# A change to a kernel

A Trainium2 kernel in raw Bass. Each change is traced through the code before it is run; then its result is given, and at the end why.

## The inputs

From the reference program:

~~~python
D_MODEL = 1024
BATCH = 1
SEQ = 512
DEPTH = 2
D_MIX = D_MODEL
D_CONV = D_MIX // 4
D_LRU = D_MIX // 4
D_ATTN = D_MIX // 2
CONV_KERNEL = 31
LRU_HEADS = 4
LRU_HEAD_DIM = D_LRU // LRU_HEADS
LRU_CONV = 4
LRU_C = 8.0
HEAD_DIM = 64
N_Q_HEADS = D_ATTN // HEAD_DIM
N_KV_HEADS = 2
GQA_REP = N_Q_HEADS // N_KV_HEADS
KV_DIM = N_KV_HEADS * HEAD_DIM
WINDOW = 128
BLOCK = 128
REL_BUCKETS = 32
REL_MAX_DIST = 128
D_FF = 2816
ALPHA = (2.0 * DEPTH) ** 0.25
BETA = (8.0 * DEPTH) ** -0.25
LN_EPS = 1e-5
D_IN = 2 * D_CONV + 2 * D_LRU + D_ATTN + 2 * KV_DIM
DEPTH_2 = 1
CTX_LEN = 256
GRID_W = 64
CHUNK = 128
ROWS_PER_CHUNK = CHUNK // GRID_W
EPS = 1e-6
SSD_HEAD_DIM = 64
SSD_HEADS = D_MODEL // SSD_HEAD_DIM
SSD_WIDTH = SSD_HEADS * SSD_HEAD_DIM
SSD_GROUPS = 4
SSD_STATE = 128
SSD_CONV = 3
DT_MIN = 0.001
DT_MAX = 0.1
GN = SSD_GROUPS * SSD_STATE
N_XBC = SSD_WIDTH + 2 * GN
N_SCAN = N_XBC + 2 * SSD_HEADS
MLP_WIDTH = D_MODEL
MLP_GROUP_DIM = 128
N_EXPERTS = 16
def setup_inputs(seed=0):
    out = dict(first_inputs(seed))
    for name, value in second_inputs(seed + 1).items():
        if name != "x":
            out[name + "_2"] = value
    return out
def setup_inputs(seed=0):
    import zlib
    import numpy as np
    out = dict(_drawn_inputs(seed))
    spreads = {}
    factors = {'lru_bx': 8.0, 'attn_sinks': 6.59, 'c_ctx_2': 2.76, 'd_skip_2': 8.0}
    for name, (base, spread) in spreads.items():
        noise = np.random.default_rng([zlib.crc32(name.encode()), seed]).standard_normal(out[name].shape)
        drawn = base * np.exp(spread * noise) if base else spread * noise
        out[name] = __import__('jax').numpy.asarray(drawn.astype(out[name].dtype))
    for name, factor in factors.items():
        out[name] = (out[name] * factor).astype(out[name].dtype)
    return out
~~~

## The kernel

This version passes the check below. Parts that the changes do not touch are left out, as marked.

~~~python
import concourse.bass as bass
from concourse import mybir
from contextlib import ExitStack
import numpy as np
def first_block_program(nc, d, mem):
    f32 = mybir.dt.float32
    ALU, ACT, AX = mybir.AluOpType, mybir.ActivationFunctionType, mybir.AxisListType
    ALPHA = (2.0 * 2) ** 0.25
    L, KT, FT, T = 2, 8, 22, 512
    HEADS, WIN = 8, 128
    SLOTS, HT, HK = 4, T // 2, FT // 2
    ctx = ExitStack()
    with ctx:
        arena, psum, scratch = mem["arena"], mem["psum"], mem["scratch"]
        cursor = [0]
        def place(*shape):
            size = int(np.prod(shape))
            v = arena[:, cursor[0]:cursor[0] + size]
            cursor[0] += size
            assert cursor[0] <= mem["size"], cursor[0]
            if len(shape) == 2:
                return v.rearrange("p (a b) -> p a b", b=shape[1])
            if len(shape) == 3:
                return v.rearrange("p (a b c) -> p a b c", b=shape[1], c=shape[2])
            return v
# ... lines 26 to 28 left out
        ident = place(128)
# ... lines 30 to 33 left out
        ring = [place(2048) for _ in range(SLOTS)]
        wsum_at = cursor[0]
        wsum = [place(3 * 512) for _ in range(2)]
# ... lines 37 to 57 left out
        mx, nmx, esink, esum, rsum = (place(2, HEADS) for _ in range(5))
        hid_at = cursor[0]
        hid = place(7, HK, HT)
        blocks = [place(5, HT) for _ in range(2)]
# ... lines 62 to 68 left out
        r_gate, i_gate, decay, mult = (place(2, T) for _ in range(4))
# ... lines 70 to 73 left out
        prob = [place(HEADS, 2 * WIN) for _ in range(2)]
# ... lines 75 to 180 left out
        MIX = [("a", 0), ("g", 0), ("a", 1), ("g", 1), ("xb", 0), ("xb", 1), ("k", 0), ("q", 0),
# ... lines 182 to 187 left out
        def _(sp):
# ... lines 189 to 286 left out
        def _(pool):
# ... lines 288 to 295 left out
            pool.memset(ident, 0.0)
# ... lines 297 to 300 left out
            pool.affine_select(out=ident, in_=ident, compare_op=ALU.not_equal, fill=1.0, base=0,
# ... lines 302 to 327 left out
            def sum_tiles(l, n):
                for i in range(3):
# ... lines 330 to 336 left out
                    else:
                        for k in (2 * i, 2 * i + 1):
                            pool.drain()
                            last = pool.tensor_tensor(acc, acc, rT[:, k, :], ALU.add)
                last.then_inc(acc_ready, 1)
# ... lines 342 to 359 left out
        def _(pe):
# ... lines 361 to 363 left out
            for j, k in enumerate(NORM_ORDER):
                if j >= 2:
                    pe.wait_ge(x_ready, j - 1)
                for t in range(4):
                    mm = pe.transpose(bank(6 + j % 2)[:, t * 128:(t + 1) * 128],
                                      x_tok[:, t, k * 128:(k + 1) * 128], ident)
                mm.then_inc(x_tr, 1)
            def parameters():
                pe.wait_ge(rows_in, 16 * 11)
                pe.wait_ge(more_rows, 16 * (11 * (L - 1) + 9))
                for l in range(L):
                    pe.transpose(psum[:, 4, l * 132:l * 132 + 70], rows[0:70, 2 * l, :], ident[0:70, 0:70])
                    mm = pe.transpose(psum[:, 4, l * 132 + 70:l * 132 + 132], rows[0:62, 2 * l + 1, :],
                                      ident[0:62, 0:62])
                pe.transpose(psum[:, 4, 264:376], rows[0:112, 4, :], ident[0:112, 0:112])
                mm = pe.transpose(psum[:, 4, 376:424], rows[0:48, 5, :], ident[0:48, 0:48])
# ... lines 380 to 383 left out
            def keep_clock(b, n):
                for _ in range(n):
                    pe.matmul(bank(b), onesD, row_of.rearrange("p g c -> p (g c)"), start=True, stop=True)
# ... lines 387 to 389 left out
            def norm_stats(n):
# ... lines 391 to 400 left out
                keep_clock(at + 3, 2 if n % 3 == 1 else 4)
# ... lines 402 to 410 left out
                keep_clock(2 if n % 3 == 1 else 4 - at, 1)
# ... lines 412 to 416 left out
                keep_clock(2 if n % 3 == 1 else 4 - at, 9 if n == 5 else (1, 3, 3)[n % 3])
# ... lines 418 to 429 left out
            def ada_columns():
                pe.wait_ge(ada_rows_in, 64 * 24)
                for h in range(2):
                    for g in range(4):
                        mm = pe.matmul(psum[:, set_at(3, 0) + 1, 48 * h:48 * h + 48],
                                       ada_rows[0:48, g, h * 128:h * 128 + 128], ident[0:48, 0:48],
# ... lines 436 to 438 left out
            def products(b0, wv, sv, k, right, first, last, sums_of=None, only=None):
                left = ((0, 0, wv[:, 0, k, 0, :], B11), (0, HT, wv[:, 1, k, 0, :], B21),
# ... lines 441 to 443 left out
                for i, (b, c, w, x) in enumerate(left):
# ... lines 445 to 448 left out
                    mm = pe.matmul(psum[:, b0 + b, c:c + HT], w, right(x), start=(first and c == 0),
                                   stop=last, skip_group_check=True)
                return mm
            def fine_product(b0, w, extra, x, fine, first):
                w = w.rearrange("p f (d k c) -> p f d k c", d=2, c=128)
                extra = extra.rearrange("p s (k c) -> p s k c", c=128)
                for n in range(7):
                    for k in range(2):
                        left, right = ((w[:, 0, 1, k, :], x(2 + k, 0)), (extra[:, 1, k, :], fine[:, 2, k, :]),
# ... lines 458 to 460 left out
                        mm = pe.matmul(psum[:, b0 + n // 4, n % 4 * 128:n % 4 * 128 + 128], left, right,
# ... lines 462 to 470 left out
            def fine_unit(f, i):
                at, j, m = ffn_at(f), f * 10 + i - 1, (i + 1) % 2
                b0 = set_at(f, m)
                raw, _ = raw_of(at, i)
# ... lines 475 to 568 left out
            def turn(l, n, r0):
                if r0 == 0:
                    pe.wait_ge(prob_ready, l * 4 + n + 1)
                for r in (r0, r0 + 1):
# ... lines 573 to 578 left out
                    for h in (2 * r, 2 * r + 1):
                        for half in ((0, 1) if n else (1,)):
                            c = ((h % 2) * 2 + half) * 128
                            mm = pe.transpose(psum[:, 2 + r % 2, c:c + 128],
                                              prob[n][:, h, half * 128:half * 128 + 128], ident)
# ... lines 584 to 598 left out
            def mixer(l):
                def unit(n, j0=0, j1=KT):
                    kind, _ = MIX[n]
# ... lines 602 to 695 left out
        def _(act):
# ... lines 697 to 717 left out
            for j, k in enumerate(NORM_ORDER):
                act.wait_ge(x_tr, j + 1)
                act.copy(xT[:, k, :], bank(6 + j % 2)).then_inc(x_ready, 1)
# ... lines 721 to 744 left out
            def ffn(f):
                at = ffn_at(f)
                def first_product(to, g, b0):
                    act.wait_ge(unit_done, g + 1)
                    act.copy(to, psum[:, b0, 0:HT]).then_inc(first_ready, 1)
                def snapshot(to, b0):
                    act.copy(snaps[:, to, :], psum[:, b0:b0 + 2, :].rearrange("p b c -> p (b c)")[:, 0:896])\
                       .then_inc(snap_done, 1)
                def silu(i):
# ... lines 754 to 757 left out
                    gate, _ = gate_up(i)
# ... lines 759 to 762 left out
                for i in range(1, UP):
                    j, b0 = f * 10 + i - 1, set_at(f, (i + 1) % 2)
                    gate, up = gate_up(i)
                    if i == 1:
                        act.wait_ge(prod_done, 4 * j + 1)
                        act.copy(p5_of(i), bank(b0 + 3)).then_inc(snap_done, 1)
                        act.wait_ge(prod_done, 4 * j + 2)
                        snapshot(gate, b0)
                    else:
# ... lines 772 to 774 left out
                        act.copy(p5_of(i), bank(b0 + 3)).then_inc(snap_done, 1)
# ... lines 776 to 791 left out
                for q in range(4):
                    if q == 3:
                        early_squares(n)
                    else:
                        for j in (2 * q, 2 * q + 1):
# ... lines 797 to 800 left out
                            act.copy(ada_part, psum[:, b, 0:256]).then_inc(ada_out, 1)
                    first_product(blocks[q % 2][:, 4, :], at + 2 * UP + 4 * q + 3, set_at(f, q % 2))
                norm(n, f % 2 * 16)
            def exps(l, n):
                act.wait_ge(max_ready, l * 4 + n + 1)
                first = 0 if n else WIN
                for h in range(HEADS):
                    p = prob[n][:, h, first:]
                    act.activation(p, p, ACT.Exp, bias=nmx[:, n % 2, h:h + 1],
                                   accum_out=esum[:, n % 2, h:h + 1])
                act.activation(esink[:, n % 2, :], esink[:, n % 2, :], ACT.Exp).then_inc(exp_ready, 1)
            def copies(l, n):
                for r in range(4):
# ... lines 814 to 816 left out
                    act.copy(probT[:, 2 * r:2 * r + 2, first:, :], src[:, :, first:, :])\
                       .then_inc(pt_ready, 1)
            def output(l, n):
                act.wait_ge(o_done, l * 4 + n + 1)
                act.copy(yT[:, 4:8, n * 128:(n + 1) * 128],
                         psum[:, 1, :].rearrange("p (j q) -> p j q", q=128)).then_inc(o_used, 1)
            def mixer(l):
# ... lines 824 to 844 left out
                for t in range(2):
                    last = act.activation(i_gate[:, t, :], bank(6 + t), ACT.Sigmoid, bias=col(BX + t))
                last.then_inc(gates_ready, 1)
                put(9)
                act.drain()
                for t in range(2):
                    act.activation(decay[:, t, :], r_gate[:, t, :], ACT.Exp, scale=col(C8 + t))
                    last = act.activation(mult[:, t, :], r_gate[:, t, :], ACT.Tanh, scale=col(NC8 + t))
                last.then_inc(decay_ready, 1)
# ... lines 854 to 889 left out
        def _(dve):
# ... lines 891 to 1010 left out
            def coarse_first(at, i):
                raw, _ = raw_of(at, i)
# ... lines 1013 to 1016 left out
            def coarse_second(at, i):
                raw, _ = raw_of(at, i)
                dve.tensor_tensor(s2, s1, raw[:, 0, 0], ALU.subtract)
            def coarse_third(at, i):
                raw, _ = raw_of(at, i)
                dve.tensor_tensor(s4_of(i), raw[:, 0, 1], s2, ALU.subtract)
            def fine_sums(at, i, which):
                _, base = raw_of(at, i)
# ... lines 1025 to 1162 left out
            def taps(out, pad, n, w, bias, first=0, end=None):
                for c in range(first, n if end is None else end):
                    for t in range(2):
                        src = pad[:, t, c:c + T]
                        if c == 0:
                            last = dve.tensor_scalar(out[:, t, :], src, col(w + t), col(bias + t),
                                                     ALU.mult, ALU.add)
                        else:
                            last = dve.scalar_tensor_tensor(out=out[:, t, :], in0=src,
# ... lines 1172 to 1175 left out
                return last
# ... lines 1177 to 1283 left out
def second_mixer_program(nc, d, mem):
    f32 = mybir.dt.float32
    ALU, ACT, AX = mybir.AluOpType, mybir.ActivationFunctionType, mybir.AxisListType
    KT, T, C = 8, 512, 256
    NT, NC, CH = 4, 2, 128
# ... lines 1289 to 1292 left out
    with ctx:
        arena, psum = mem["arena"], mem["psum"]
        cursor = [0]
        def place(*shape):
            size = int(np.prod(shape))
            v = arena[:, cursor[0]:cursor[0] + size]
            cursor[0] += size
            assert cursor[0] <= mem["size"], cursor[0]
            if len(shape) == 2:
                return v.rearrange("p (a b) -> p a b", b=shape[1])
            if len(shape) == 3:
                return v.rearrange("p (a b c) -> p a b c", b=shape[1], c=shape[2])
            return v
# ... lines 1306 to 1308 left out
        ident = place(128)
        mod = place(49, 2)[:, 1:, :]
        params = place(160)
        ring = [place(2048) for _ in range(2)]
# ... lines 1313 to 1320 left out
        dt, dta, dt_y, dt_z, dt_q, dt_s = (place(6, 32) for _ in range(6))
# ... lines 1322 to 1341 left out
        state = [place(NT, 1024) for _ in range(2)]
        scan_at = cursor[0]
        df, db, cf, cb = (place(2, 4, CH) for _ in range(4))
        before = arena[:, scan_at:scan_at + 4096]
# ... lines 1346 to 1368 left out
        HT = T // 2
# ... lines 1370 to 1413 left out
        def _(sp):
# ... lines 1415 to 1489 left out
        def _(pool):
# ... lines 1491 to 1532 left out
        def _(pe):
# ... lines 1534 to 1549 left out
            def keep_clock(b, n):
                for _ in range(n):
                    pe.matmul(bank(b), onesD, res[:, 0, :], start=True, stop=True)
# ... lines 1553 to 1580 left out
            def to_tokens(x, n, round0, x_count):
                pe.wait_ge(s["xbc_ready"], x_count)
                for r in range(3 * n):
# ... lines 1584 to 1586 left out
                    for q in range(4):
                        mm = pe.transpose(psum[:, 6 + r % 2, q * 128:(q + 1) * 128],
                                          x[:, 4 * part + q, c * CH:(c + 1) * CH], ident)
# ... lines 1590 to 1600 left out
            def states(k0, some, unit0=None):
                for k, (way, t, _, _) in enumerate(some, k0):
# ... lines 1603 to 1617 left out
            keep_clock(3, 1)
# ... lines 1619 to 1623 left out
            for j, b in enumerate((2, 3, 6, 7)):
                for k in (2 * j, 2 * j + 1):
                    for t in range(NC):
                        at = (k % 2) * C + t * 128
                        mm = pe.transpose(psum[:, b, at:at + 128], c_tok[:, t, k * 128:(k + 1) * 128], ident)
# ... lines 1629 to 1718 left out
            for r in range(2):
                for q in range(4):
                    mm = pe.transpose(psum[:, 2 + r, q * 128:(q + 1) * 128], ws_in[:, 4 * r + q, :], ident)
# ... lines 1722 to 1790 left out
            keep_clock(0, 5)
        @block.scalar
        def _(act):
# ... lines 1794 to 1798 left out
            def unit_copies(pair, pad, width):
                for side in range(2):
                    act.wait_ge(unit_done, pair * 2 + side + 3)
                    act.copy(pad[:, side, 1:1 + width], psum[:, side, 0:width]).then_inc(bank_free[side], 1)
# ... lines 1803 to 1819 left out
            def token_copies(n, round0):
                for r in range(3 * n):
# ... lines 1822 to 1824 left out
                    act.copy(to, bank(6 + r % 2)).then_inc(s["tr_used"], 1)
# ... lines 1826 to 1831 left out
            for j, b in enumerate((2, 3, 6, 7)):
                act.wait_ge(s["ctx_tr"], j + 1)
                act.copy(c_flat[:, j * 512:(j + 1) * 512], bank(b))
# ... lines 1835 to 1863 left out
            def decay_matrices(n):
# ... lines 1865 to 1871 left out
                for way, m, ready in ((1, db, "fb_ready"), (0, df, "ff_ready")):
                    for h in range(4):
                        at = H * way + 4 * g + h
                        last = act.activation(m[:, b, h, :], m[:, b, h, :], ACT.Exp,
                                              bias=nacum[:, c, at:at + 1])
                    last.then_inc(s[ready], 1)
# ... lines 1878 to 1886 left out
            for n in range(NT * G):
# ... lines 1888 to 1900 left out
                if n >= 14:
                    act.wait_ge(s["v_mean"], 1)
                    for t in (2 * n - 28, 2 * n - 27):
                        act.activation(sq_v, v_tok[:, t, :], ACT.Square, accum_out=v_var[:, t:t + 1])
# ... lines 1905 to 1911 left out
            for r in range(2):
                last = act.copy(ws_T[:, 4 * r:4 * r + 4, :].rearrange("p a b -> p (a b)"), bank(2 + r))
            last.then_inc(s["ws_ok"], 1)
# ... lines 1915 to 1933 left out
            for u in range(20):
                act.wait_ge(unit_done, JOINT + u + 3)
                act.copy(blocks[u % 4][:, 4, :], psum[:, 4 * (u % 2), 0:HT]).then_inc(s["first_ok"], 1)
# ... lines 1937 to 1941 left out
        def _(dve):
# ... lines 1943 to 1961 left out
            dve.tensor_reduce(same_head, ident.rearrange("p (g h) -> p h g", h=32), AX.X, ALU.add)
            dve.sem_inc(s["zero_ok"], 1)
            def scan_units(pair0, n, pad, width, tile0=0):
                for i in range(n):
                    for side in range(2):
# ... lines 1967 to 1970 left out
                        for c in (1, 2):
                            dve.drain()
                            last = dve.scalar_tensor_tensor(out=o, in0=pad[:, side, c:c + width], scalar=w[c],
                                                            in1=o, op0=ALU.mult, op1=ALU.add)
                        last.then_inc(s["conv_done"], 1)
# ... lines 1976 to 2023 left out
            def weigh(k):
                way, t, _, _ = all_steps[k]
# ... lines 2026 to 2083 left out
            def masked(n):
# ... lines 2085 to 2088 left out
                for m, at, mask in ((df, 2 + 3 * b, mask_f), (db, 3 + 3 * b, mask_b)):
                    last = dve.tensor_tensor(m[:, b, :, :], psum[:, at, :].rearrange("p (h i) -> p h i", i=CH),
                                             mask.unsqueeze(1).to_broadcast([128, 4, CH]), ALU.add)
                last.then_inc(s["tm_ready"], 1)
# ... lines 2093 to 2104 left out
            def skip(n):
# ... lines 2106 to 2108 left out
                for t in range(2):
                    k = 2 * g + t
                    last = dve.scalar_tensor_tensor(out=y[:, k, chunk], in0=xbc[:, k, chunk],
# ... lines 2112 to 2114 left out
                last.then_inc(s["y_used"], 1)
# ... lines 2116 to 2119 left out
            for n in range(NT * G):
# ... lines 2121 to 2131 left out
                if n in (12, 13):
                    for t in (2 * n - 24, 2 * n - 23):
                        last = dve.tensor_scalar(v_tok[:, t, :], v_tok[:, t, :], v_sum[:, t:t + 1], None, ALU.subtract)
                    if n == 13:
                        last.then_inc(s["v_mean"], 1)
# ... lines 2137 to 2261 left out
def experts_program(nc, d, mem):
    f32 = mybir.dt.float32
    ALU, ACT, AX = mybir.AluOpType, mybir.ActivationFunctionType, mybir.AxisListType
    KT, T, NT, E, CAP, D = 8, 512, 4, 16, 64, 1024
    PAIRS, SLOTS, UNITS = E // 2, 18, 24
    ctx = ExitStack()
    with ctx:
        arena, psum = mem["arena"], mem["psum"]
        xf_dram = nc.dram_tensor("gathered_from", (T, D), f32, kind="Internal").ap()
        slots_from = mem["slots_from"]
        cursor, limit = [0], [slots_from]
        def place(*shape):
            size = int(np.prod(shape))
            v = arena[:, cursor[0]:cursor[0] + size]
            cursor[0] += size
            assert cursor[0] <= limit[0], cursor[0]
            if len(shape) == 2:
                return v.rearrange("p (a b) -> p a b", b=shape[1])
            if len(shape) == 3:
                return v.rearrange("p (a b c) -> p a b c", b=shape[1], c=shape[2])
            return v
        res = place(KT, T)
        ident = place(128)
        mod = place(49, 2)[:, 1:, :]
        params = place(160)
        onesD, eps6 = place(128), place(1)
        nscale = place(KT)
        root = place(128)
        rstd_tok = place(NT)
        same_expert = place(32)
# ... lines 2292 to 2297 stand in the diff
        by_row = place(2, KT)
        token = place(1)
        y = place(D)
        gate_row = place(D)
        rows_at = place(2, T)
        pair_rows = place(PAIRS, 128)[0:E]
        xg_hid = place(3 * D)
        scatters = place(3, T)
        token_iota = place(T)
        cursor[0], limit[0] = slots_from + 32768, mem["size"]
        res_tok = place(NT, D)
        xg_tok = place(D)
        index = ctx.enter_context(nc.sbuf_tensor("expert_tokens", [128, 1], mybir.dt.uint32))
        def two_rows(at):
            return arena[:, at:at + 2 * D].rearrange("p (r c) -> p r c", r=2)
        def interleaved(x, k):
            return x[:, 256 * (k // 2) + k % 2:256 * (k // 2) + 256:2]
        late = (slots_from + 8192, slots_from + 16384, 0)
        ring = mem["expert_slots"] + [two_rows(at + 2 * D * i) for at in late for i in range(2)]
        squares = arena[:, late[0]:late[0] + KT * T].rearrange("p (a b) -> p a b", b=T)
        xf_tok = arena[:, late[1]:late[1] + NT * D].rearrange("p (a b) -> p a b", b=D)
        out_tok = arena[:, slots_from:slots_from + NT * D].rearrange("p (a b) -> p a b", b=D)
        final_w = ring[2][:, 0, :]
# ... lines 2321 to 2326 stand in the diff
        aff_rows, slot_rows = rows_at[0:E, 0, :], rows_at[0:E, 1, :]
# ... lines 2328 to 2334 stand in the diff
        def landed(n):
            return 16 * (n // SLOTS + 1)
        def used(n):
            return SLOTS + n + 1
        block = ctx.enter_context(nc.Block())
        @block.sync
        def _(sp):
            sp.dma_start(w_router, d["router_w_2"][0].rearrange("(k p) e -> p k e", p=128))\
              .then_inc(s["router_in"], 16)
            sp.dma_start(slot_of_part, d["slot_of_partition"]).then_inc(s["const_in"], 16)
            sp.dma_start(pair_rows, d["pair_selector"]).then_inc(s["const_in"], 16)
            def load(n):
                q, u = n // UNITS, n % UNITS
                name, j, e = ("w_gate_2", "w_up_2", "w_down_2")[u // KT], u % KT // 2, u % 2
                src = d[name][0, 2 * q + e, j * 256:(j + 1) * 256, :]
                sp.dma_start(ring[n % SLOTS], src.rearrange("(p r) c -> p r c", r=2)).then_inc(w_ready[n % SLOTS], 16)
            sp.wait_ge(s["var_done"], 1)
            load(12)
            load(13)
            sp.wait_ge(s["tok_ok"], 2 * NT)
            load(16)
            load(17)
            for t in range(NT):
                sp.wait_ge(s["xf_ok"], t + 1)
                sp.dma_start(xf_dram[t * 128:(t + 1) * 128, :], xf_tok[:, t, :]).then_inc(s["xf_out"], 16)
            sp.wait_ge(s["xf_out"], 16 * NT)
            load(14)
            load(15)
            for n in range(SLOTS, UNITS * PAIRS):
                sp.wait_ge(s["unit_used"], used(n - SLOTS))
                load(n)
            last = UNITS * PAIRS - SLOTS + (2 - UNITS * PAIRS) % SLOTS
            sp.wait_ge(s["unit_used"], used(last))
            sp.dma_start(final_w, d["final_norm_w_2"].partition_broadcast(128)).then_inc(s["final_in"], 16)
            for t in range(NT):
                sp.wait_ge(s["out_ok"], t + 1)
                sp.dma_start(d["out"][0, t * 128:(t + 1) * 128, :], out_tok[:, t, :]).then_inc(s["out_done"], 16)
            sp.wait_ge(s["out_done"], 16 * NT)
        @block.gpsimd
        def _(pool):
            pool.memset(onesD, 1.0 / 1024)
            pool.memset(w_scaled, 0.0)
            pool.memset(ones_row, 1.0)
            pool.memset(eps6, 1e-6)
# ... lines 2379 to 2388 stand in the diff
        @block.tensor
        def _(pe):
            pe.sem_inc(s["unit_used"], SLOTS)
            def to_rows(rounds):
                for r in rounds:
                    if r >= 2:
                        pe.wait_ge(s["tok_ok"], r - 1)
                    for k in range(4):
                        out = psum[:, 6 + r % 2, k * 128:(k + 1) * 128]
                        if r < 2 * NT:
                            mm = pe.transpose(out, res[:, 4 * (r % 2) + k, (r // 2) * 128:(r // 2 + 1) * 128], ident)
                        else:
                            col = mod[:, 40 + 4 * (r % 2) + k, 0:1]
                            mm = pe.matmul(out, col.to_broadcast([128, 128]), ident, start=True, stop=True)
                    mm.then_inc(s["tok_tr"], 1)
            to_rows(range(2))
            pe.wait_ge(s["consts"], 1)
            for k in range(KT):
                pe.wait_ge(s["sq_dve" if k % 2 else "sq_act"], k // 2 + 1)
                for g in range(4):
                    mm = pe.matmul(psum[32 * g:32 * g + 32, 5, 0:128], onesD[:, 0:32],
                                   squares[:, k, g * 128:g * 128 + 128], start=(k == 0), stop=(k == KT - 1))
            mm.then_inc(s["var_done"], 1)
            pe.wait_ge(s["ws_ready"], 1)
            for j in range(2):
                for g in range(4):
# ... lines 2415 to 2417 left out
            for k in range(KT):
                mm = pe.matmul(psum[:, 3, 0:E], mod[:, 24 + k, 0:1].to_broadcast([128, 128]), w_router[:, k, :],
                               start=(k == 0), stop=(k == KT - 1))
            mm.then_inc(s["shift_done"], 1)
            pe.wait_ge(s["root_ok"], 1)
            pe.transpose(psum[:, 1, 0:128], root, ident).then_inc(s["root_tr"], 1)
            pe.wait_ge(s["part_ok"], 1)
            for t in range(NT):
                mm = pe.matmul(psum[:, 4, t * E:(t + 1) * E], logit_part[:, t * 128:(t + 1) * 128],
                               same_expert[:, 0:E], start=True, stop=True)
            mm.then_inc(s["logit_done"], 1)
            to_rows(range(2, 4))
            pe.wait_ge(s["aff_ok"], 1)
            for t in range(NT):
                mm = pe.transpose(psum[0:E, 0, t * 128:(t + 1) * 128], aff[:, t, :], ident)
            mm.then_inc(s["affT_done"], 1)
            to_rows(range(4, 2 * NT + 2))
            for r in range(2):
                for h in range(2):
                    for w, x in enumerate((nscale, mod[:, 24:32, 0])):
                        mm = pe.matmul(psum[64 * h:64 * h + 64, 5, 8 * w + r:8 * w + 8:2], ident[:, r::2], x[:, h::2],
                                       start=True, stop=True, skip_group_check=True)
            mm.then_inc(s["perm_done"], 1)
            def keep_clock(n):
                for _ in range(n):
                    pe.matmul(psum[:, 3, :], onesD, ident.unsqueeze(1).to_broadcast([128, 4, 128]), start=True,
# ... lines 2444 to 2455 stand in the diff
                    if k % 4 == 3:
                        mm.then_inc(s["xg_tr"], 1)
            def both_experts(bank0, x, n, j):
                for e in range(2):
                    pe.wait_ge(w_ready[(n + e) % SLOTS], landed(n + e))
                for r in range(2):
                    k = 2 * j + r
                    for half in range(2):
                        for e in range(2):
                            mm = pe.matmul(psum[64 * e:64 * e + 64, bank0 + half, :], x[:, k, 64 * e:64 * e + 64],
                                           ring[(n + e) % SLOTS][:, r, half * 512:(half + 1) * 512],
                                           start=(k == 0), stop=(k == KT - 1))
                mm.then_inc(s["unit_used"], 2)
            def put_back(q, m, bank):
                if m < 2:
                    pe.wait_ge(s["y_free"], 2 * q + m + 1)
                t, half = m // 2, m % 2
                pe.matmul(psum[:, bank, :], scatters[:, q % 3, t * 128:(t + 1) * 128],
                          y[:, half * 512:(half + 1) * 512], start=True, stop=True)\
                  .then_inc(s["sc_done"], 1)
            def put_back_after(q, m):
                if m >= 2:
                    pe.wait_ge(s["res_ok"], 8 * q + m - 1)
                elif q:
                    pe.wait_ge(s["res_ok"], 8 * q)
# ... lines 2481 to 2491 stand in the diff
                if q:
                    for m in (4, 5):
                        put_back_after(q - 1, m)
                if q + 1 < PAIRS:
                    pe.wait_ge(s["scat_ok"], q + 2)
                for k in range(KT):
                    if k % 4 == 0:
                        pe.wait_ge(s["hid_ok"], 2 * q + k // 4 + 1)
                    mm = pe.transpose(psum[:, k // 4, (k % 4) * 128:(k % 4 + 1) * 128],
                                      interleaved(hid, k), ident)
                    if k % 4 == 3:
                        mm.then_inc(s["hT_done"], 1)
                if q:
                    for m in (6, 7):
                        put_back_after(q - 1, m)
                for j in range(KT // 2):
                    if j == 0:
                        pe.wait_ge(s["hT_act"], q + 1)
                    if j == 2:
                        pe.wait_ge(s["hT_dve"], q + 1)
                    both_experts(6, hidT, UNITS * q + 2 * KT + 2 * j, j)
# ... lines 2513 to 2522 stand in the diff
                if m >= 4:
                    pe.wait_ge(s["res_ok"], 8 * (PAIRS - 1) + m - 3)
                put_back(PAIRS - 1, m, m % 4)
        @block.scalar
        def _(act):
            for k in range(0, KT, 2):
                act.activation(squares[:, k, :], res[:, k, :], ACT.Square).then_inc(s["sq_act"], 1)
            act.wait_ge(s["consts"], 1)
            act.activation(root[:, 0:1], eps6, ACT.Sqrt)
            act.drain()
            act.wait_ge(s["var_done"], 1)
            act.activation(root, psum[:, 5, 0:128], ACT.Sqrt, bias=eps6).then_inc(s["std_ready"], 1)
            act.wait_ge(s["part_done"], 1)
            act.copy(logit_part, psum[:, 2, :]).then_inc(s["part_ok"], 1)
            def rows_out(rounds):
                for r in rounds:
                    act.wait_ge(s["tok_tr"], r + 1)
                    to = res_tok[:, r // 2, :] if r < 2 * NT else gate_row
                    act.copy(to[:, (r % 2) * 512:(r % 2 + 1) * 512], psum[:, 6 + r % 2, :]).then_inc(s["tok_ok"], 1)
            rows_out(range(2))
            act.wait_ge(s["aff_sub"], 1)
            act.activation(aff, aff, ACT.Exp).then_inc(s["aff_exp"], 1)
            rows_out(range(2, 2 * NT))
            act.wait_ge(s["rstd_ok"], 1)
            act.drain()
            for t in range(NT):
                act.activation(xf_tok[:, t, :], res_tok[:, t, :], ACT.Copy, scale=rstd_tok[:, t:t + 1])\
                   .then_inc(s["xf_ok"], 1)
# ... lines 2551 to 2556 stand in the diff
                for k in range(4):
                    last = act.activation(xg[:, k, :], psum[:, 2, k * 128:(k + 1) * 128], ACT.Identity,
                                          bias=by_row[:, 1, k:k + 1], scale=by_row[:, 0, k:k + 1])
                last.then_inc(s["xg_act"], 1)
            gathered(0)
            for q in range(PAIRS):
                act.wait_ge(s["unit_used"], used(UNITS * q + KT - 1))
                act.activation(hid, psum[:, 0:2, :].rearrange("p b c -> p (b c)"), ACT.Silu)\
                   .then_inc(s["silu_ok"], 1)
                act.wait_ge(s["hT_done"], 2 * q + 1)
                act.copy(hidT[:, 0:4, :].rearrange("p k c -> p (k c)"), psum[:, 0, :]).then_inc(s["hT_act"], 1)
                if q + 1 < PAIRS:
                    gathered(q + 1)
            act.wait_ge(s["f_one"], 1)
            act.activation(f_sq, f_rstd, ACT.Sqrt)
            act.drain()
            for t in range(NT):
                act.wait_ge(s["res_ok"], KT * (PAIRS - 1) + 2 * t + 2)
                act.activation(xf_tok[:, t, :], res_tok[:, t, :], ACT.Square, accum_out=f_sq[:, t:t + 1])
                act.drain()
                act.activation(f_rstd[:, t:t + 1], f_sq[:, t:t + 1], ACT.Sqrt, scale=1.0 / D, bias=eps6)\
                   .then_inc(s["fstd"], 1)
        @block.vector
        def _(dve):
            scale2 = mod[:, 32:40, 0:1].rearrange("p k w -> p (k w)")
            dve.scalar_tensor_tensor(out=nscale, in0=scale2, scalar=1.0, in1=params[:, 72:80],
# ... lines 2583 to 2589 left out
            dve.tensor_tensor(w_scaled[:, :, 0:E], w_router, nscale.unsqueeze(2).to_broadcast([128, KT, E]), ALU.mult)\
               .then_inc(s["ws_ready"], 1)
            dve.tensor_reduce(same_expert, ident.rearrange("p (g h) -> p h g", h=32), AX.X, ALU.add)
            dve.memset(xg_tok[:, 0:T], 1.0)
            dve.wait_ge(s["std_ready"], 1)
            dve.reciprocal(root, root)
            dve.drain()
            dve.sem_inc(s["root_ok"], 1)
            dve.wait_ge(s["root_tr"], 1)
            dve.tensor_copy(rstd_tok, psum[:, 1, 0:128].rearrange("p (g c) -> p g c", c=32)[:, :, 0])
            dve.drain()
            dve.sem_inc(s["rstd_ok"], 1)
            dve.wait_ge(s["logit_done"], 1)
            logits = psum[:, 4, 0:NT * E].rearrange("p (t e) -> p t e", e=E)
            dve.tensor_tensor(aff, logits, rstd_tok.unsqueeze(2).to_broadcast([128, NT, E]), ALU.mult)
            dve.wait_ge(s["shift_done"], 1)
            dve.drain()
            dve.tensor_tensor(aff, aff, psum[:, 3, 0:E].unsqueeze(1).to_broadcast([128, NT, E]), ALU.add)
            dve.drain()
            dve.tensor_reduce(amax, aff, AX.X, ALU.max)
            dve.drain()
            dve.tensor_tensor(aff, aff, amax.unsqueeze(2).to_broadcast([128, NT, E]), ALU.subtract)\
               .then_inc(s["aff_sub"], 1)
            dve.wait_ge(s["aff_exp"], 1)
            dve.tensor_reduce(asum, aff, AX.X, ALU.add)
            dve.drain()
            dve.reciprocal(asum, asum)
            dve.drain()
            dve.tensor_tensor(aff, aff, asum.unsqueeze(2).to_broadcast([128, NT, E]), ALU.mult)\
               .then_inc(s["aff_ok"], 1)
            dve.tensor_tensor_scan(token_iota, xg_tok[:, 0:T], xg_tok[:, 0:T], 0.0, ALU.mult, ALU.add)
# ... lines 2621 to 2633 stand in the diff
            dve.wait_ge(s["consts"], 1)
            dve.tensor_tensor_scan(pos, ones_row, taken, 0.0, ALU.mult, ALU.add)
# ... lines 2636 to 2651 stand in the diff
                dve.wait_ge(s["xg_tr"], 2 * q + 2)
                for k in range(4, KT):
                    last = dve.tensor_scalar(xg[:, k, :], psum[:, 3, (k - 4) * 128:(k - 3) * 128],
                                             by_row[:, 0, k:k + 1], by_row[:, 1, k:k + 1], ALU.mult, ALU.add)
                last.then_inc(s["xg_dve"], 1)
            def add_back(q, m, bank):
                dve.wait_ge(s["sc_done"], q * 8 + (m + 1))
                part = res_tok[:, m // 2, (m % 2) * 512:(m % 2 + 1) * 512]
                dve.tensor_tensor(part, part, psum[:, bank, :], ALU.add).then_inc(s["res_ok"], 1)
            def weigh(q):
                dve.wait_ge(s["unit_used"], used(UNITS * q + UNITS - 1))
                for h in range(2):
                    part = slice(512 * h, 512 * h + 512)
                    dve.tensor_tensor(y[:, part], psum[:, 6 + h, :], gate_row[:, part], ALU.mult)\
                       .then_inc(s["y_free"], 1)
            def pair(q):
                if q == 0:
                    dve.wait_ge(s["tok_ok"], 2 * NT + 2)
                else:
                    weigh(q - 1)
                    for m in range(4):
                        add_back(q - 1, m, 4 + m % 2)
                if q + 1 < PAIRS:
                    tokens_of(q + 1)
                dve.wait_ge(s["silu_ok"], q + 1)
                dve.wait_ge(s["unit_used"], used(UNITS * q + 2 * KT - 1))
                for h in range(2):
                    part = hid[:, h * 512:h * 512 + 512]
                    dve.tensor_tensor(part, part, psum[:, 2 + h, :], ALU.mult).then_inc(s["hid_ok"], 1)
                if q:
                    for m in (4, 5):
                        add_back(q - 1, m, 4 + m % 2)
                dve.wait_ge(s["hT_done"], 2 * q + 2)
                dve.tensor_copy(hidT[:, 4:8, :].rearrange("p k c -> p (k c)"), psum[:, 1, :]).then_inc(s["hT_dve"], 1)
                if q:
                    for m in (6, 7):
                        add_back(q - 1, m, 4 + m % 2)
                if q + 1 < PAIRS:
                    gathered(q + 1)
            def finish(t):
                dve.wait_ge(s["fstd"], t + 1)
                dve.reciprocal(f_rstd[:, t:t + 1], f_rstd[:, t:t + 1])
                dve.drain()
# ... lines 2695 to 2702 stand in the diff
            dve.wait_ge(s["final_in"], 16)
            for t in range(NT):
                for m in (2 * t, 2 * t + 1):
                    add_back(PAIRS - 1, m, m % 4)
                if t:
                    finish(t - 1)
            finish(NT - 1)
    nc.clear_and_free_semaphores(mem["expert_in"])
_INS = ("x rel_bias ln_g ln_b ffn_w_gate ffn_w_up ffn_w_down w_in conv_dw_w conv_dw_b conv_ln_g conv_ln_b "
        "lru_conv_w lru_conv_b lru_wa lru_ba lru_wx lru_bx lru_lambda attn_sinks w_out c_2 ctx_2 c_ctx_2 "
        "ada_w_2 ada_b_2 norm1_w_2 norm2_w_2 w_in_2 conv_w_2 conv_b_2 dt_bias_2 a_log_2 d_skip_2 "
        "ssd_norm_w_2 sgu_ln_w_2 sgu_ln_b_2 w_s_2 b_s_2 w_pa_2 w_pb_2 w_o_2 router_w_2 w_gate_2 w_up_2 "
        "w_down_2 final_norm_w_2").split()
def shape_constants():
    dist = 127 - np.arange(128)
    far = 16 + (np.log(np.maximum(dist, 1) / 16) / np.log(8) * 16).astype(int)
    bucket = np.where(dist < 16, dist, np.minimum(far, 31))
    onehot = (np.arange(32)[:, None] == bucket[None, :]).astype(np.float32)
    part = np.arange(128)
    selector = (np.arange(16)[:, None, None] == 2 * np.arange(8)[None, :, None] + part // 64)
    return {"bucket_onehot": onehot, "slot_iota": np.arange(64, dtype=np.float32),
            "slot_of_partition": (part % 64).astype(np.float32)[:, None],
            "pair_selector": selector.astype(np.float32)}
def build(nc, d):
    f32 = mybir.dt.float32
    size = 53000
    scratch = nc.dram_tensor("band_scratch", (8, 128, 384), f32, kind="Internal").ap()
    d["res_scratch"] = nc.dram_tensor("residual_scratch", (128, 8, 512), f32, kind="Internal").ap()
    with ExitStack() as ctx:
        mem = {"arena": ctx.enter_context(nc.sbuf_tensor("arena", [128, size], f32)),
               "psum": ctx.enter_context(nc.psum_tensor("psum", [128, 8, 512], f32)),
# ... lines 2734 to 2757 left out
~~~

## The check

Each version is built for the chip and then run in the instruction-level simulator with its race detector on. The run must end, and the outputs must be finite and agree with the reference within bounds. A version can fail by a data race, a semaphore race, a deadlock, NaN or inf, wrong values, a read of memory that it has not written, or a refusal by the build. The simulator fills memory that was never written with NaN and refuses most reads of bytes that still belong to an earlier tile.

## Change 1, to the kernel above

~~~diff
--- before.py
+++ after.py
@@ -2292,6 +2292,7 @@
         w_router = place(KT, E)
         w_scaled = place(KT, 32)
         f_sq, f_rstd = place(NT), place(NT)
+        slot_tok = place(NT, 2)
         aff = place(NT, E)
         amax, asum = place(NT), place(NT)
         slot_of_part, slot_plus = place(1), place(1)
@@ -2321,6 +2322,7 @@
         xg, hidT = (xg_hid[:, i * D:(i + 1) * D].rearrange("p (a b) -> p a b", b=128) for i in (0, 2))
         hid = xg_hid[:, D:2 * D]
         logit_part = y[:, 0:T]
+        picks = y[:, T:2 * T].rearrange("p (t e c) -> p t e c", t=NT, e=2)
         wide = xg_hid[0:E, :]
         aff_row, left, taken, pos, ones_row = (wide[:, i * T:(i + 1) * T] for i in range(5))
         top8 = wide[:, 5 * T:5 * T + 8]
@@ -2328,7 +2330,7 @@
         s = {n: mem["sem"]("e_" + n) for n in (
             "consts const_in ws_ready sq_act sq_dve router_in part_done part_ok shift_done var_done std_ready root_ok "
             "root_tr rstd_ok logit_done aff_sub aff_exp xf_ok xf_out "
-            "aff_ok affT_done slot_ok tok_tr tok_ok final_in "
+            "aff_ok affT_done aff_copied slot_ok slot_tr picks_ok tok_tr tok_ok final_in "
             "perm_done perm_ok unit_used rows_done gates_done scat_ok token_ok gather_in xg_tr xg_act xg_dve silu_ok hid_ok hT_done hT_act hT_dve "
             "y_free sc_done res_ok fstd f_one out_ok out_done").split()}
         w_ready = mem["expert_in"] + [mem["sem"](f"e_w_ready{i}") for i in range(len(mem["expert_in"]), SLOTS)]
@@ -2379,10 +2381,9 @@
             pool.drain()
             pool.sem_inc(s["consts"], 1)
             pool.wait_ge(s["xf_out"], 16 * NT)
-            for q in range(PAIRS):
-                pool.wait_ge(s["token_ok"], q + 1)
-                if q:
-                    pool.wait_ge(s["xg_tr"], 2 * q)
+            for q in range(1, PAIRS):
+                pool.wait_ge(s["token_ok"], q)
+                pool.wait_ge(s["xg_tr"], 2 * q)
                 pool.indirect_dma_start(xg_tok, None, xf_dram,
                                         bass.IndirectOffsetOnAxis(ap=index[:, 0:1], axis=0))\
                     .then_inc(s["gather_in"], 16)
@@ -2444,12 +2445,22 @@
                               stop=True)
             keep_clock(12)
             def rows_of(q):
-                pe.matmul(psum[:, 0, :], pair_rows[:, q, :], slot_rows, start=True, stop=True)\
+                b = 0 if q else 4
+                pe.matmul(psum[:, b, :], pair_rows[:, q, :], slot_rows, start=True, stop=True)\
                   .then_inc(s["rows_done"], 1)
-                pe.matmul(psum[:, 1, :], pair_rows[:, q, :], aff_rows, start=True, stop=True)\
+                pe.matmul(psum[:, b + 1, :], pair_rows[:, q, :], aff_rows, start=True, stop=True)\
                   .then_inc(s["gates_done"], 1)
+            def picked():
+                pe.wait_ge(s["picks_ok"], 1)
+                for k in range(KT):
+                    for t in range(NT):
+                        mm = pe.matmul(psum[:, 2 + k // 4, (k % 4) * 128:(k % 4 + 1) * 128],
+                                       interleaved(res_tok[:, t, :], k), picks[:, t, :, :].rearrange("p e c -> p (e c)"),
+                                       start=(t == 0), stop=(t == NT - 1))
+                    if k % 4 == 3:
+                        mm.then_inc(s["xg_tr"], 1)
             def gathered(q):
-                pe.wait_ge(s["gather_in"], 16 * q + 16)
+                pe.wait_ge(s["gather_in"], 16 * q)
                 for k in range(KT):
                     mm = pe.transpose(psum[:, 2 + k // 4, (k % 4) * 128:(k % 4 + 1) * 128],
                                       interleaved(xg_tok, k), ident)
@@ -2481,11 +2492,15 @@
                 put_back(q, m, 4 + m % 2)
             def pair(q):
                 pe.wait_ge(s["xg_act"], q + 1)
-                pe.wait_ge(s["xg_dve"], q + 1)
                 for u in range(0, 2 * KT, 2):
+                    if u == 4:
+                        pe.wait_ge(s["xg_dve"], q + 1)
                     both_experts(2 * (u // KT), xg, UNITS * q + u, u % KT // 2)
                     if q and u in (2, 4, 6, 8):
                         put_back_after(q - 1, (u - 2) // 2)
+                    if q == 0 and u == 2:
+                        pe.wait_ge(s["const_in"], 32)
+                        rows_of(0)
                     if u == 10 and q + 1 < PAIRS:
                         pe.wait_ge(s["silu_ok"], q + 1)
                         rows_of(q + 1)
@@ -2513,10 +2528,12 @@
                     if j == 2 and q + 1 < PAIRS:
                         gathered(q + 1)
             pe.wait_ge(s["slot_ok"], 1)
-            pe.wait_ge(s["const_in"], 32)
-            rows_of(0)
-            keep_clock(6)
-            gathered(0)
+            for t in range(NT):
+                mm = pe.transpose(psum[:, 6, t * E:(t + 1) * E], slot_rows[:, t * 128:(t + 1) * 128], ident[0:E, 0:E])
+            mm.then_inc(s["slot_tr"], 1)
+            keep_clock(2)
+            picked()
+            pe.wait_ge(s["aff_copied"], 1)
             for q in range(PAIRS):
                 pair(q)
             for m in range(2 * NT):
@@ -2551,6 +2568,8 @@
             rows_out(range(2 * NT, 2 * NT + 2))
             act.wait_ge(s["perm_done"], 1)
             act.copy(by_row.rearrange("p w k -> p (w k)"), psum[:, 5, 0:2 * KT]).then_inc(s["perm_ok"], 1)
+            act.wait_ge(s["affT_done"], 1)
+            act.copy(aff_rows, psum[0:E, 0, :]).then_inc(s["aff_copied"], 1)
             act.drain()
             def gathered(q):
                 act.wait_ge(s["xg_tr"], 2 * q + 1)
@@ -2621,13 +2640,12 @@
             dve.wait_ge(s["const_in"], 32)
             dve.tensor_scalar(slot_plus, slot_of_part, 1.0, None, ALU.add)
             dve.wait_ge(s["affT_done"], 1)
-            dve.tensor_copy(left, psum[0:E, 0, :])
-            dve.tensor_copy(aff_rows, psum[0:E, 0, :])
-            for _ in range(CAP // 8):
-                dve.drain()
-                dve.max(top8, left)
-                dve.drain()
-                dve.match_replace(left, top8, left, -1.0)
+            for i in range(CAP // 8):
+                rest = left if i else psum[0:E, 0, :]
+                dve.drain()
+                dve.max(top8, rest)
+                dve.drain()
+                dve.match_replace(left, top8, rest, -1.0)
             dve.drain()
             dve.tensor_scalar(taken, left, 0.0, None, ALU.is_lt)
             dve.drain()
@@ -2636,16 +2654,26 @@
             dve.drain()
             dve.tensor_tensor(slot_rows, pos, taken, ALU.mult).then_inc(s["slot_ok"], 1)
             def tokens_of(q):
-                sc = scatters[:, q % 3, :]
+                sc, b = scatters[:, q % 3, :], 0 if q else 4
                 dve.wait_ge(s["rows_done"], q + 1)
-                dve.scalar_tensor_tensor(out=xg_tok[:, 0:T], in0=psum[:, 0, :], scalar=slot_plus, in1=token_iota,
-                                         op0=ALU.is_equal, op1=ALU.mult, accum_out=token)
-                dve.drain()
-                dve.tensor_scalar(index[:, 0:1], token, -1.0, None, ALU.add).then_inc(s["token_ok"], 1)
-                dve.tensor_scalar(sc, psum[:, 0, :], slot_plus, None, ALU.is_equal)
+                if q:
+                    dve.scalar_tensor_tensor(out=xg_tok[:, 0:T], in0=psum[:, b, :], scalar=slot_plus, in1=token_iota,
+                                             op0=ALU.is_equal, op1=ALU.mult, accum_out=token)
+                    dve.drain()
+                    dve.tensor_scalar(index[:, 0:1], token, -1.0, None, ALU.add).then_inc(s["token_ok"], 1)
+                dve.tensor_scalar(sc, psum[:, b, :], slot_plus, None, ALU.is_equal)
                 dve.wait_ge(s["gates_done"], q + 1)
                 dve.drain()
-                dve.tensor_tensor(sc, sc, psum[:, 1, :], ALU.mult).then_inc(s["scat_ok"], 1)
+                dve.tensor_tensor(sc, sc, psum[:, b + 1, :], ALU.mult).then_inc(s["scat_ok"], 1)
+            def pick():
+                dve.wait_ge(s["slot_tr"], 1)
+                dve.tensor_copy(slot_tok, psum[:, 6, 0:NT * E].rearrange("p (t e) -> p t e", e=E)[:, :, 0:2])
+                dve.drain()
+                for t in range(NT):
+                    for e in range(2):
+                        last = dve.tensor_scalar(picks[:, t, e, :], token_iota[:, 0:CAP], slot_tok[:, t, e:e + 1],
+                                                 rstd_tok[:, t:t + 1], ALU.is_equal, ALU.mult)
+                last.then_inc(s["picks_ok"], 1)
             def gathered(q):
                 if q == 0:
                     dve.wait_ge(s["perm_ok"], 1)
@@ -2695,8 +2723,9 @@
                 dve.scalar_tensor_tensor(out=out_tok[:, t, :], in0=res_tok[:, t, :], scalar=f_rstd[:, t:t + 1],
                                          in1=final_w, op0=ALU.mult, op1=ALU.mult).then_inc(s["out_ok"], 1)
             dve.memset(f_rstd, 1.0).then_inc(s["f_one"], 1)
+            pick()
+            gathered(0)
             tokens_of(0)
-            gathered(0)
             for q in range(PAIRS):
                 pair(q)
             weigh(PAIRS - 1)
~~~

### Trace

1. Hunks in order.
 - `slot_tok = place(NT, 2)` adds 8 floats per partition.
 - `picks` aliases `y[:, T:2*T]`.
 - New semaphores: `aff_copied`, `slot_tr`, `picks_ok`.
 - The Pool gather loop starts at q=1 with `token_ok` >= q.
 - `rows_of(0)` moves to banks 4 and 5; `picked()` builds pair 0 in banks 2 and 3; `gather_in` is awaited at 16*q.
 - `pair` defers `xg_dve` to u=4 and calls `rows_of(0)` at u=2.
 - Before pair 0, PE transposes `slot_rows` into bank 6.
 - ACT copies bank 0 to `aff_rows`.
 - DVE takes its first `max` and `match_replace` straight from bank 0.
 - `tokens_of(0)` uses banks 4 and 5 and writes no index; `pick()` is new; `gathered(0)` now precedes `tokens_of(0)`.

2. Is there aliasing harm in `picks`? Its size is 4*2*64 = 512 floats, exactly y's upper half. `logit_part` holds 0:512. `weigh(0)` writes y only after `unit_used` for unit 23, and PE has read picks long before. This closes. `slot_tok` costs 32 bytes.

3. Are the values of pair 0 right? `token_iota` is a scan of ones, so columns 0:64 hold 1..64. `pos` is the running count of taken tokens, and `slot_rows` is that rank or 0, so `token_iota == slot_tok` marks slot c at rank c+1. The old path compared with `slot_plus`, which is the same number. The factor `rstd_tok[:, t]` replaces the scale ACT applied to `xf_tok`. The stationary `interleaved(res_tok[:, t, :], k)` is [128 tokens, 128 channels] and the moving operand is [128 tokens, 2*64], giving channel by 64e+c, the layout the transposes of `xg_tok` gave. Experts 0 and 1 are columns 0:2 of each t. Values agree.

4. Accumulation in banks 2 and 3: for each k four matmuls run t=0..3, `start` at t=0. Groups finish one after another, so clearing the bank's bits hurts no open group. `res_tok` must be complete: `to_rows` at r=9 waits `tok_ok` >= 8, so rounds 0..7 have been copied. Closed.

5. Gather counts: `tokens_of(1)` raises `token_ok` to 1; Pool at q=1 waits 1 and `xg_tr` >= 2, which `picked` supplies. PE `gathered(1)` waits 16; at q=7 it is 112, from seven gathers. The scratch write of `xg_tok` in `tokens_of(2)` follows `rows_of(2)`, which PE issues after `gathered(1)`, and matmuls complete in order. Counts hold.

6. Deadlock? DVE order is `pick`, `gathered(0)`, `tokens_of(0)`. PE issues slot transposes, `picked`, units 0 and 2, `rows_of(0)`, then waits `xg_dve` >= 1. DVE's `gathered(0)` needs only `perm_ok` and `xg_tr` 2. `tokens_of(0)` needs `rows_done` 1, issued before or around that wait. `aff_copied` comes from ACT before its own `gathered(0)`. At u=0 and 2, k is 0..3, the half ACT wrote; k=4 begins at u=4. No cycle.

7. Banks 4 and 5 for `rows_of(0)`: ACT's `by_row` read of bank 5 precedes `xg_act` on ACT, which PE awaited. DVE's logits read of bank 4 precedes `aff_ok`. The next writer is `put_back(0, 0, 4)`, behind `y_free`, which DVE raises after `tokens_of(0)`. Closed. `aff_rows` is ready by the wait on `aff_copied`.

8. Bank 6 before the slot transposes: who used it last? `to_rows` writes `psum[:, 6 + r % 2]`; round 8 goes to bank 6 and ACT reads it with `act.copy(to[...], psum[:, 6 + r % 2, :])`, raising `tok_ok` to 9. What does PE wait for after round 8? Round 9 waits `tok_ok` >= 8, which covers rounds 0..7 only. The permutation matmuls and `keep_clock(12)` wait for nothing. Then comes `slot_ok` and `pe.transpose(psum[:, 6, ...])`.

9. Does `slot_ok` carry ACT's round 8 read? DVE's chain up to it waits `const_in`, `affT_done` and `consts`. `affT_done` is raised before rounds 4 onward. `tok_ok` >= 2*NT+2 is waited by DVE only inside `pair(0)`, later. ACT meanwhile has rounds 4..7 and four 1024-wide `xf_tok` activations ahead of the round 8 copy. DVE has sixteen 512-wide passes, so that copy may well finish first, but only by timing. Before the change bank 6 was next written by `both_experts(6, ...)`, behind `xg_act`, which follows `rows_out` on ACT. That cover is absent here: a write and a read of `psum[:, 6, 0:64]` with no order.

10. Bank 0, partitions 0..15: DVE runs `dve.max(top8, rest)` and `match_replace` from it after `affT_done`; ACT runs `act.copy(aff_rows, psum[0:E, 0, :])` after `affT_done` and `perm_done`. Does anything separate them? `perm_done` comes from PE and depends on ACT's `tok_ok`, not on DVE. Nothing does. The Trainium skill's PSUM page says that two engines in one bank and quadrant at once raise a collision, reads against reads included. ACT's copy likely falls much later in time, so this is possible rather than certain. PE's later writes of bank 0 are safe after `slot_ok` and `aff_copied`.

11. Legality: `max` and `match_replace` take a single PSUM tensor input on VectorE; `picks` uses two fp32 pointer scalars; the slot transpose is [16,128] with `ident[0:E, 0:E]`. Each is fine. The picks' inputs are drained.

12. Weighing: values, counts and liveness hold. The unordered pair on bank 6 (PE write over ACT's round 8 read) is the strongest fault, and the bank 0 reads are a second. The forecast is a data race.

Verdict before the run: it fails with a data race (chance of passing: 23 in 100).

### Result

The version failed with a data race.

~~~text
PsumBankConflict: PSUM bank conflict (core 0): Activation READ(psum) and the earlier DVE READ(psum) both use PSUM bank 0, partitions 0-31, and nothing orders them: the earlier instruction is DVE instruction #2287 and engine Activation is only synchronized with DVE instructions through #2283.
Prior Instruction I-18033 : DVE MatchReplace out=[dt.float32@arena_set+9882:[[53000, 16], [1, 512]]] in=[dt.float32@arena_set+11930:[[53000, 16], [1, 8]], dt.float32@psum_set:[[4096, 16], [1, 512]]] imm_value=-1.0 
Current Instruction I-17897 : ACT TensorCopy wait:S[e_affT_done]>=1 out=[dt.float32@arena_set+7322:[[53000, 16], [1, 512]]] in=[dt.float32@psum_set:[[4096, 16], [1, 512]]]  update:S[e_aff_copied]++1
~~~

## Trying a fix

Step 10 found it: the earlier read is DVE #2287, the first MatchReplace I-18033; the current one is ACT TensorCopy I-17897, synchronized only through #2283. The copy must follow slot_ok. Steps 8 and 9's bank 6 slip needs tok_ok nine as well.

~~~diff
--- before.py
+++ after.py
@@ -2529,4 +2529,5 @@
                         gathered(q + 1)
             pe.wait_ge(s["slot_ok"], 1)
+            pe.wait_ge(s["tok_ok"], 2 * NT + 1)
             for t in range(NT):
                 mm = pe.transpose(psum[:, 6, t * E:(t + 1) * E], slot_rows[:, t * 128:(t + 1) * 128], ident[0:E, 0:E])
@@ -2570,4 +2571,5 @@
             act.copy(by_row.rearrange("p w k -> p (w k)"), psum[:, 5, 0:2 * KT]).then_inc(s["perm_ok"], 1)
             act.wait_ge(s["affT_done"], 1)
+            act.wait_ge(s["slot_ok"], 1)
             act.copy(aff_rows, psum[0:E, 0, :]).then_inc(s["aff_copied"], 1)
             act.drain()
~~~

DVE raises slot_ok after its last bank 0 read, so ACT's copy follows both reads; tok_ok at 9 puts the round 8 read before the bank 6 transposes. DVE needs nothing later from ACT to reach slot_ok, and by_row is copied before the new wait, so no cycle forms. Bank 0 stays unwritten until aff_copied. No space or count changes. The remaining risk is a hidden second fault in left-out lines or in the values. Chance of passing: 86 in 100.

The patched version passed the check.

The pass confirms that both readers of bank 0 are ordered and that the new waits close no cycle in the simulator; the patched version was not run on a chip. The `slot_ok` wait cures the fault, but gives up any overlap of ACT's copy with trips two to eight, which read `left`. By the printed code, a semaphore raised by the first `match_replace` would be enough, but no run tried it. The `tok_ok` hunk was not tested alone.

## Why change 1 failed

The deciding rule is in the message and the Trainium skill's PSUM page: two engines on one bank and 32-partition quadrant need an order, reads included. Before the change both copies from the bank stood on DVE, so one engine made them in queue order.

A chip would be harmed if the reads overlapped: colliding reads raise the error and mostly return wrong data. No run on a chip shows whether they overlap here.

The trace in hindsight. Step 10 decided it, with the exact pair and the read-against-read rule. Its words "`perm_done` comes from PE and depends on ACT's `tok_ok`, not on DVE" are false: PE waited for `aff_ok`, a DVE increment, earlier in its queue. That increment precedes the selection, so the finding stands.

Step 12 ranked bank 6 as "the strongest fault"; the message names bank 0. The bank 6 pair of steps 8 and 9 follows from the printed waits, since round 9 waits only for `tok_ok` 8, but no run reported it. The patched version orders it too: PE waits for `tok_ok` at `2 * NT + 1`, which is 9, before the slot transposes. The passing run bears out step 6 ("No cycle") and step 3 ("Values agree") in the simulator.

To carry over. When a change moves one of two reads of the same PSUM bank and 32-partition quadrant to another engine, check that semaphore waits, direct or through other engines, order the two readers with each other, because a shared wait on the producer does not.
